# A change to a kernel

A Trainium2 kernel in Tile. Each change is traced through the code before it is run; then its result is given, and at the end why.

## The inputs

From the reference program:

~~~python
D_MODEL = 1024
BATCH = 1
SEQ = 256
DEPTH = 2
HEAD_DIM = 64
N_Q_HEADS = 8
N_KV_HEADS = 2
GQA_GROUPS = N_Q_HEADS // N_KV_HEADS
WINDOW = 128
BLOCK = 128
ATTN_WIDTH = N_Q_HEADS * HEAD_DIM
KV_WIDTH = N_KV_HEADS * HEAD_DIM
POOL_WINDOWS = (2, 4, 8, 16)
N_POOL_GROUPS = len(POOL_WINDOWS)
POOL_WIDTH = D_MODEL - ATTN_WIDTH
POOL_GROUP = POOL_WIDTH // N_POOL_GROUPS
AB_IN_WIDTH = ATTN_WIDTH + 2 * KV_WIDTH + POOL_WIDTH
AB_OUT_WIDTH = ATTN_WIDTH + POOL_WIDTH
RWKV_HEAD = 64
RWKV_HEADS = D_MODEL // RWKV_HEAD
DECAY_LORA = 64
AAA_LORA = 64
GATE_LORA = 128
N_SHIFT_MIX = 6
D_FF = 2816
N_A_LAYERS = (DEPTH + 1) // 2
N_C_LAYERS = DEPTH // 2
RMS_EPS = 1e-6
GN_EPS = 64e-5
kernel_name = "hybrid_swa_pool_rwkv7_macaron"
~~~

The reference program's inputs, by name, type and shape:

~~~text
x: float32 [1, 256, 1024]
ffn_norm: float32 [2, 2, 1024]
ffn_w_gate: float32 [2, 2, 1024, 2816]
ffn_w_up: float32 [2, 2, 1024, 2816]
ffn_w_down: float32 [2, 2, 2816, 1024]
ab_norm: float32 [1, 1024]
ab_w_in: float32 [1, 1024, 1280]
q_norm: float32 [1, 64]
k_norm: float32 [1, 64]
attn_sinks: float32 [1, 8]
pool_w: float32 [1, 4, 128, 128]
pool_scale: float32 [1, 512]
ab_w_out: float32 [1, 1024, 1024]
c_norm: float32 [1, 1024]
c_mu: float32 [1, 6, 1024]
c_w_r: float32 [1, 1024, 1024]
c_w_k: float32 [1, 1024, 1024]
c_w_v: float32 [1, 1024, 1024]
c_w0: float32 [1, 1024]
c_w1: float32 [1, 1024, 64]
c_w2: float32 [1, 64, 1024]
c_a0: float32 [1, 1024]
c_a1: float32 [1, 1024, 64]
c_a2: float32 [1, 64, 1024]
c_g1: float32 [1, 1024, 128]
c_g2: float32 [1, 128, 1024]
c_k_k: float32 [1, 1024]
c_k_a: float32 [1, 1024]
c_r_k: float32 [1, 16, 64]
c_lnx_w: float32 [1, 1024]
c_lnx_b: float32 [1, 1024]
c_w_o: float32 [1, 1024, 1024]
~~~

## The kernel

This version passes the check below.

~~~python
import math
from contextlib import ExitStack
import numpy as np
import concourse.bass as bass
import concourse.tile as tile
from concourse import mybir
F32 = mybir.dt.float32
F32R = mybir.dt.float32r
AF = mybir.ActivationFunctionType
ALU = mybir.AluOpType
AX = mybir.AxisListType
PSUM = bass.MemoryType.PSUM
D = 1024
KT = 8
FF = 2816
NG = 11
C = 64
POOL_EVERY = 100
POOL_C = 2
LAG = 1
PRE = 2
RAW = 6
RING = 3
BIG = 8
TAIL = 3
HEAD = 5
LEVELS = (16, 32)
B = 16
EM05 = math.exp(-0.5)
POOL_WINDOWS = (2, 4, 8, 16)
def shape_constants():
    f = np.float32
    out = {}
    out["ident"] = np.eye(128, dtype=f)
    slopes = 2.0 ** (-8.0 * np.arange(1, 9) / 8)
    qi = np.arange(128)[:, None]
    kj = np.arange(256)[None, :]
    dist = qi - kj + 128
    ok = (dist >= 0) & (dist < 128)
    out["alibi"] = np.stack([np.where(ok, -s * dist, -1e30) for s in slopes], 1).astype(f)
    band = np.zeros((128, 4, 2, 128), f)
    edge = np.zeros((128, 4, 16), f)
    t = np.arange(128)
    for g, w in enumerate(POOL_WINDOWS):
        d = t[None, :] - t[:, None]
        inside = (d >= 0) & (d < w)
        for h in range(2):
            count = np.minimum(t + 1 + 128 * h, w)
            band[:, g, h, :] = inside / count[None, :] - np.eye(128)
        d = t[None, :16] + 128 - t[:, None]
        edge[:, g, :] = ((d >= 0) & (d < w)) / w
    out["band"] = band
    out["edge"] = edge
    s = np.arange(128)[:, None]
    tt = np.arange(128)[None, :]
    same = (s // C) == (tt // C)
    mid = (tt // C) * C + C // 2 - 1
    tri = np.where(same & (s <= tt) & (s > mid), 1.0, 0.0) - np.where(same & (s > tt) & (s <= mid), 1.0, 0.0)
    before = np.zeros((128, 2), f)
    for c in range(2):
        before[c * C:c * C + C // 2, c] = -0.5 * EM05
    out["tri"] = np.concatenate([(0.5 * EM05 * tri).astype(f), before], 1)
    row = np.arange(128)
    si = row[:, None] % C
    ti = np.arange(C)[None, :]
    blk = (row[:, None, None] // C) == np.arange(2)[None, :, None]
    su = si < ti
    iu = si <= ti
    out["centre"] = (np.eye(128) - (row[:, None] // C == row[None, :] // C) / 64.0).astype(f)
    out["m_bd"] = (su[:, None, :] & blk).astype(f)
    out["m_si"] = np.concatenate([su, iu], 1).astype(f)
    out["m_lo"] = np.stack([(si // m % 2 == 1) & (ti // m == si // m - 1) for m in LEVELS], 1).astype(f)
    return out
def lay_out(inp):
    a = {k: np.asarray(v) for k, v in inp.items()}
    o = dict(shape_constants())
    o["x"] = a["x"].reshape(2, 128, D)
    gate = a["ffn_w_gate"].reshape(4, KT // 2, 2, 128, NG, 256)
    up = a["ffn_w_up"].reshape(4, KT // 2, 2, 128, NG, 256)
    gu = np.stack([gate, up], 0)
    o["w_gu"] = np.ascontiguousarray(gu.transpose(1, 5, 2, 4, 3, 0, 6)).reshape(4, NG, 4, 128, 1024)
    o["w_dn"] = np.ascontiguousarray(a["ffn_w_down"]).reshape(4, NG, 2, 128, 1024)
    o["gain"] = np.concatenate([a["ffn_norm"].reshape(4, D), a["ab_norm"], a["c_norm"]], 0)
    w_in = a["ab_w_in"][0]
    qp = np.stack([w_in[:, :512], w_in[:, 768:]], 0).reshape(2, 4, 2, 128, 512)
    o["w_qp"] = np.ascontiguousarray(qp.transpose(0, 1, 3, 2, 4)).reshape(2, 4, 128, 1024)
    kv = w_in[:, 512:768].reshape(2, 4, 128, 256)
    o["w_kv"] = np.ascontiguousarray(kv.transpose(0, 2, 1, 3)).reshape(2, 128, 1024)
    def by_column(w):
        w = w.reshape(-1, 4, 2, 128, 2, 512).transpose(0, 4, 1, 3, 2, 5)
        return np.ascontiguousarray(w).reshape(-1, 2, 4, 128, 1024)
    o["w_out"] = by_column(a["ab_w_out"])
    o["qk_gain"] = np.stack([np.tile(a["q_norm"][0], 2), np.tile(a["k_norm"][0], 2)], 1)
    o["sinks"] = a["attn_sinks"]
    o["pool_w"] = np.ascontiguousarray(a["pool_w"][0].transpose(1, 0, 2))
    o["pool_scale"] = np.ascontiguousarray(a["pool_scale"][0].reshape(4, 128).T)
    w3 = np.stack([a["c_w_k"][0], a["c_w_r"][0], a["c_w_v"][0], a["c_w_o"][0]], 0)
    o["w_rkvo"] = by_column(w3)
    o["mu"] = np.ascontiguousarray(a["c_mu"][0].reshape(6, 8, 128).transpose(2, 0, 1))
    l1 = np.concatenate([a["c_w1"][0], a["c_a1"][0]], 1).reshape(8, 128, 128)
    o["lora_wa"] = np.ascontiguousarray(l1.transpose(1, 0, 2)).reshape(128, 1024)
    o["lora_g"] = np.ascontiguousarray(a["c_g1"][0].reshape(8, 128, 128).transpose(1, 0, 2)).reshape(128, 1024)
    z = np.zeros((63, D), np.float32)
    o["lora_w2"] = np.concatenate([a["c_w2"][0], a["c_w0"], z], 0)
    o["lora_a2"] = np.concatenate([a["c_a2"][0], a["c_a0"], z], 0)
    o["lora_g2"] = a["c_g2"][0]
    o["chan"] = np.stack([a["c_k_k"][0], a["c_k_a"][0], a["c_r_k"][0].reshape(D), a["c_lnx_w"][0], a["c_lnx_b"][0]], 0)
    return {k: np.ascontiguousarray(v) for k, v in o.items()}
def bc(ap, axis, n):
    a = ap.unsqueeze(axis)
    shape = list(a.shape)
    shape[axis] = n
    return a.broadcast_to(shape)
class Trunk:
    def __init__(self, ctx, tc, A, out, dbg=None):
        self.tc, self.nc, self.A, self.out, self.dbg = tc, tc.nc, A, out, dbg
        self.nsplit = 0
        nc = self.nc
        P = lambda name, **k: ctx.enter_context(tc.tile_pool(name=name, **k))
        self.keep = P("keep", bufs=1)
        self.ring = P("ring", bufs=4)
        self.act = P("act", bufs=2)
        self.one = P("one", bufs=1)
        self.small = P("small", bufs=2)
        self.ps = P("ps", bufs=2, space=PSUM)
        self.dram = P("dram", bufs=2, space=bass.MemoryType.DRAM)
        self.constants()
    def mixer_pool(self, name):
        self.mix = ExitStack()
        self.mx = self.mix.enter_context(self.tc.tile_pool(name=name, bufs=1))
        self.msmall = self.mix.enter_context(self.tc.tile_pool(name=name + "s", bufs=2))
    def mixer_free(self):
        self.mix.close()
    def const(self, name, shape, src=None, eng=None, pool=None):
        t = (pool or self.keep).tile(shape, F32, name=name)
        (eng or self.nc.scalar).dma_start(out=t, in_=src if src is not None else self.A[name])
        return t
    def constants(self):
        nc, A = self.nc, self.A
        self.X = []
        for h in range(2):
            t = self.keep.tile([128, D], F32, name=f"x{h}")
            nc.sync.dma_start(out=t, in_=A["x"][h])
            self.X.append(t)
        self.ident = self.const("ident", [128, 128])
        self.mhalf = self.keep.tile([128, 8], F32, name="mhalf")
        nc.gpsimd.memset(self.mhalf, -0.5)
    def raw(self, src):
        t = self.ring.tile([128, 1024], F32, name="raw", bufs=RAW)
        self.nc.sync.dma_start(out=t, in_=src)
        return t
    def split(self, src):
        nc = self.nc
        raw = self.raw(src)
        ring, bufs = self.rings[self.nsplit % len(self.rings)]
        hi = ring.tile([128, 1024], F32R, name="whi", bufs=bufs)
        lo = ring.tile([128, 1024], F32R, name="wlo", bufs=bufs)
        nc.scalar.copy(out=hi, in_=raw)
        self.nsplit += 1
        if self.nsplit % self.pool_every == 0:
            nc.gpsimd.tensor_tensor(out=lo, in0=raw, in1=hi.bitcast(F32), op=ALU.subtract)
        else:
            nc.vector.tensor_tensor(out=lo, in0=raw, in1=hi.bitcast(F32), op=ALU.subtract)
        return hi, lo
    def mm3(self, out, xh, xl, wh, wl, start, stop):
        mm = self.nc.tensor.matmul
        mm(out, xh, wh, start=start, stop=False)
        mm(out, xh, wl, start=False, stop=False)
        mm(out, xl, wh, start=False, stop=stop)
    def rstd(self, ss, n, scale, eps, name, clamp=None):
        nc = self.nc
        r = (self.small if n == 1 else self.msmall).tile([128, n], F32, name=name)
        if clamp is None:
            nc.gpsimd.tensor_scalar(out=r, in0=ss, scalar1=scale, scalar2=eps, op0=ALU.mult, op1=ALU.add)
        else:
            nc.vector.tensor_scalar(out=r, in0=ss, scalar1=clamp, scalar2=None, op0=ALU.max)
        nc.gpsimd.tensor_tensor(out=r, in0=r, in1=self.mhalf[:, :n], op=ALU.pow)
        return r
    def norm_T(self, h, gi, consume):
        nc = self.nc
        ss = self.small.tile([128, 2], F32, name="ss")
        hn = []
        for b in range(2):
            hn.append(self.one.tile([128, 512], F32, name="hn", bufs=3))
            nc.scalar.activation(out=hn[b], in_=self.X[h][:, b * 512:(b + 1) * 512], func=AF.Square,
                                 accum_out=ss[:, b:b + 1])
        nc.gpsimd.tensor_tensor(out=ss[:, 0:1], in0=ss[:, 0:1], in1=ss[:, 1:2], op=ALU.add)
        r = self.rstd(ss[:, 0:1], 1, 1.0 / D, 1e-6, "rs")
        for b in range(2):
            s = slice(b * 512, (b + 1) * 512)
            gain = self.row(self.A["gain"][gi, s], "gain")
            nc.vector.scalar_tensor_tensor(out=hn[b], in0=self.X[h][:, s], scalar=r, in1=gain,
                                           op0=ALU.mult, op1=ALU.mult)
            ps = self.ps.tile([128, 4, 128], F32, name=f"acc{h}{b}", bufs=1)
            for i in range(4):
                nc.tensor.transpose(ps[:, i, :], hn[b][:, i * 128:(i + 1) * 128], self.ident)
            consume(b, ps)
    def xt_tiles(self, h):
        def part(n):
            t = [self.one.tile([128, 4, 128], F32R, name=f"{n}{h}{b}") for b in range(2)]
            f = lambda k: t[k // 4][:, k % 4, :]
            f.tiles = t
            return f
        return part("xh"), part("xl")
    def hilo(self, src, hi, lo):
        self.nc.scalar.copy(out=hi, in_=src)
        self.nc.vector.tensor_tensor(out=lo, in0=src, in1=hi.bitcast(F32), op=ALU.subtract)
    def norm_split(self, h, gi):
        xh, xl = self.xt_tiles(h)
        def consume(b, ps):
            self.hilo(ps, xh.tiles[b], xl.tiles[b])
        self.norm_T(h, gi, consume)
        return xh, xl
    def acc_tile(self, h):
        return [self.ps.tile([128, 512], F32, name=f"acc{h}{c}", bufs=1) for c in range(2)]
    def ffn_begin(self, st, h, f):
        st[h] = dict(f=f, x=self.norm_split(h, f), acc=None, n=0)
    def ffn_weights(self, f, g):
        A = self.A
        return ([self.split(A["w_gu"][f, g, p]) for p in range(4)],
                [self.split(A["w_dn"][f, g, p]) for p in range(2)])
    def ffn_unit(self, st, h, w):
        nc = self.nc
        wgu, wdn = w
        s_ = st[h]
        xh, xl = s_["x"]
        gu = self.ps.tile([128, 512], F32, name="gu")
        for k in range(KT):
            wh, wl = wgu[k // 2]
            s = slice(k % 2 * 512, k % 2 * 512 + 512)
            self.mm3(gu, xh(k), xl(k), wh[:, s], wl[:, s], k == 0, k == KT - 1)
        t = self.act.tile([128, 256], F32, name="t")
        nc.scalar.activation(out=t, in_=gu[:, :256], func=AF.Tanh, scale=0.5)
        nc.vector.scalar_tensor_tensor(out=t, in0=t, scalar=1.0, in1=gu[:, :256], op0=ALU.add, op1=ALU.mult)
        nc.vector.tensor_tensor(out=t, in0=t, in1=gu[:, 256:], op=ALU.mult)
        ps = self.ps.tile([128, 2, 128], F32, name="tp", bufs=1)
        for j in range(2):
            nc.tensor.transpose(ps[:, j, :], t[:, j * 128:(j + 1) * 128], self.ident)
        ah = self.act.tile([128, 2, 128], F32R, name="ah")
        al = self.act.tile([128, 2, 128], F32R, name="al")
        self.hilo(ps, ah, al)
        if s_["acc"] is None:
            s_["acc"] = self.acc_tile(h)
        n = s_["n"]
        for j in range(2):
            wh, wl = wdn[j]
            for c in range(2):
                s = slice(c * 512, (c + 1) * 512)
                self.mm3(s_["acc"][c], ah[:, j, :], al[:, j, :], wh[:, s], wl[:, s],
                         n == 0 and j == 0, n == NG - 1 and j == 1)
        s_["n"] += 1
    def ffn_end(self, st, h):
        nc = self.nc
        assert st[h]["n"] == NG
        for c in range(2):
            s = slice(c * 512, (c + 1) * 512)
            nc.vector.scalar_tensor_tensor(out=self.X[h][:, s], in0=st[h]["acc"][c], scalar=0.25,
                                           in1=self.X[h][:, s], op0=ALU.mult, op1=ALU.add)
    def add_acc(self, h, acc):
        for c in range(2):
            s = slice(c * 512, (c + 1) * 512)
            self.nc.vector.tensor_tensor(out=self.X[h][:, s], in0=acc[c], in1=self.X[h][:, s], op=ALU.add)
    def project(self, src, xs, accs, done=None):
        for c in range(2):
            for p in range(4):
                wh, wl = self.split(src[c, p])
                for (xh, xl), acc in zip(xs, accs):
                    for j in range(2):
                        k, s = 2 * p + j, slice(j * 512, (j + 1) * 512)
                        self.mm3(acc[c], xh(k), xl(k), wh[:, s], wl[:, s], k == 0, k == 7)
            if done:
                done(c)
    def ab_setup(self):
        nc, A = self.nc, self.A
        s = self.ab = {}
        self.mixer_pool("ab")
        s["kbd"] = self.mx.tile([128, 2, 2, 256], F32, name="kbd")
        nc.gpsimd.memset(s["kbd"], 0.0)
        s["qkg"] = self.const("qk_gain", [128, 2], pool=self.mx)
        s["sink"] = self.mx.tile([128, 8], F32, name="sink")
        nc.scalar.dma_start(out=s["sink"], in_=A["sinks"][0].partition_broadcast(128))
        s["ps"] = self.const("pool_scale", [128, 4], pool=self.mx)
        s["edge"] = self.const("edge", [128, 4, 16], pool=self.mx)
        s["v"] = [self.mx.tile([128, 2, 64], F32, name=f"v{h}") for h in range(2)]
        s["p"] = [self.mx.tile([128, 512], F32, name=f"p{h}") for h in range(2)]
    def ab_in(self, halves):
        nc, A = self.nc, self.A
        st = {}
        for h in halves:
            st[h] = dict(x=self.norm_split(h, 4), acc=self.acc_tile(h))
        for c in range(2):
            for p in range(4):
                wh, wl = self.split(A["w_qp"][c, p])
                for h in halves:
                    xh, xl = st[h]["x"]
                    for j in range(2):
                        k, s = 2 * p + j, slice(j * 512, (j + 1) * 512)
                        self.mm3(st[h]["acc"][c], xh(k), xl(k),
                                 wh[:, s], wl[:, s], k == 0, k == 7)
        for h in halves:
            st[h]["kv"] = self.ps.tile([128, 256], F32, name="gu")
        for p in range(2):
            wh, wl = self.split(A["w_kv"][p])
            for h in halves:
                xh, xl = st[h]["x"]
                for j in range(4):
                    k, s = 4 * p + j, slice(j * 256, (j + 1) * 256)
                    self.mm3(st[h]["kv"], xh(k), xl(k), wh[:, s], wl[:, s], k == 0, k == 7)
        return st
    def ab_mix(self, h, st):
        nc, A, ab = self.nc, self.A, self.ab
        acc, kv = st["acc"], st["kv"]
        one, small = self.mx, self.msmall
        v, pz, kbd = ab["v"][h], ab["p"][h], ab["kbd"]
        bank = self.banks(("ms", f"acc{h}0"))
        tk = small.tile([128, 128], F32, name="tk", bufs=1)
        nc.scalar.activation(out=tk, in_=kv[:, :128], func=AF.Square)
        sk = small.tile([128, 2], F32, name="sk")
        nc.vector.tensor_reduce(out=sk, in_=tk.rearrange("p (a b) -> p a b", a=2), axis=AX.X, op=ALU.add)
        rk = self.rstd(sk, 2, 1.0 / 64, 1e-6, "rk")
        kd = one.tile([128, 2, 2, 64], F32, name="kd")
        nc.vector.tensor_tensor(out=kd, in0=bc(kv[:, :128].rearrange("p (a b) -> p a b", a=2), 2, 2),
                                in1=bc(bc(rk, 2, 2), 3, 64), op=ALU.mult)
        nc.scalar.copy(out=v, in_=kv[:, 128:].rearrange("p (a b) -> p a b", a=2))
        kps = bank([128, 2, 128])
        for a in range(2):
            nc.tensor.transpose(kps[:, a, :], kd[:, a].rearrange("p a b -> p (a b)"), self.ident)
        for b in range(2):
            r = slice(64 * b, 64 * b + 64)
            nc.scalar.activation(out=kbd[r, :, b, 128 * h:128 * h + 128], in_=kps[r], func=AF.Copy,
                                 scale=ab["qkg"][r, 1:2])
        tq = one.tile([128, 512], F32, name="tq")
        nc.scalar.activation(out=tq, in_=acc[0], func=AF.Square)
        sq = small.tile([128, 8], F32, name="sq")
        nc.vector.tensor_reduce(out=sq, in_=tq.rearrange("p (a b) -> p a b", a=8), axis=AX.X, op=ALU.add)
        rq = self.rstd(sq, 8, 1.0 / 64, 1e-6, "rq")
        nc.vector.tensor_tensor(out=tq.rearrange("p (a b) -> p a b", a=8),
                                in0=acc[0].rearrange("p (a b) -> p a b", a=8), in1=bc(rq, 2, 64), op=ALU.mult)
        qps = bank([128, 4, 128])
        for i in range(4):
            nc.tensor.transpose(qps[:, i, :], tq[:, i * 128:(i + 1) * 128], self.ident)
        qT = one.tile([128, 4, 128], F32, name="qT")
        nc.scalar.activation(out=qT, in_=qps, func=AF.Copy, scale=ab["qkg"][:, 0:1])
        nc.scalar.copy(out=pz, in_=acc[1])
        k0 = 0 if h else 128
        nk = 256 - k0
        s = one.tile([128, 8, nk], F32, name="s")
        mx = small.tile([128, 8], F32, name="mx")
        for i in range(4):
            bias = one.tile([128, 2, nk], F32, name="bias", bufs=2)
            nc.scalar.dma_start(out=bias, in_=A["alibi"][:, 2 * i:2 * i + 2, k0:])
            sps = bank([128, 2, nk])
            nc.tensor.matmul(sps, qT[:, i, :], kbd[:, i // 2, :, 0:nk], start=True, stop=True)
            nc.vector.scalar_tensor_tensor(out=s[:, 2 * i:2 * i + 2, :], in0=sps, scalar=0.125, in1=bias,
                                           op0=ALU.mult, op1=ALU.add)
            nc.vector.tensor_reduce(out=mx[:, 2 * i:2 * i + 2], in_=s[:, 2 * i:2 * i + 2, :], axis=AX.X, op=ALU.max)
        nc.vector.tensor_tensor(out=mx, in0=mx, in1=ab["sink"], op=ALU.max)
        nm = small.tile([128, 8], F32, name="nm")
        nc.vector.tensor_scalar(out=nm, in0=mx, scalar1=-1.0, scalar2=None, op0=ALU.mult)
        es = small.tile([128, 8], F32, name="es")
        nc.vector.tensor_tensor(out=es, in0=ab["sink"], in1=mx, op=ALU.subtract)
        nc.scalar.activation(out=es, in_=es, func=AF.Exp)
        den = small.tile([128, 8], F32, name="den")
        for i in range(8):
            nc.scalar.activation(out=s[:, i, :], in_=s[:, i, :], func=AF.Exp, bias=nm[:, i:i + 1],
                                 accum_out=den[:, i:i + 1])
        nc.vector.tensor_tensor(out=den, in0=den, in1=es, op=ALU.add)
        rden = small.tile([128, 8], F32, name="rden")
        nc.vector.reciprocal(out=rden, in_=den)
        nb = nk // 128
        pT = one.tile([128, nb, 8, 128], F32, name="pT")
        for b in range(nb):
            for q in range(2):
                tp = bank([128, 4, 128])
                for i in range(4):
                    nc.tensor.transpose(tp[:, i, :], s[:, 4 * q + i, b * 128:(b + 1) * 128], self.ident)
                if q:
                    nc.scalar.copy(out=pT[:, b, 4 * q:4 * q + 4, :], in_=tp)
                else:
                    nc.vector.tensor_copy(out=pT[:, b, 4 * q:4 * q + 4, :], in_=tp)
        ops = bank([128, 8, 64])
        for i in range(8):
            for b in range(nb):
                vv = ab["v"][h - nb + 1 + b]
                nc.tensor.matmul(ops[:, i, :], pT[:, b, i, :], vv[:, i // 4, :], start=b == 0, stop=b == nb - 1)
        o = one.tile([128, 512], F32, name="tq")
        nc.vector.tensor_tensor(out=o.rearrange("p (a b) -> p a b", a=8), in0=ops, in1=bc(rden, 2, 64), op=ALU.mult)
        mh, ml = self.xt_tiles(h)
        tp = bank([128, 4, 128])
        for i in range(4):
            nc.tensor.transpose(tp[:, i, :], o[:, i * 128:(i + 1) * 128], self.ident)
        self.hilo(tp, mh.tiles[0], ml.tiles[0])
        band = one.tile([128, 4, 128], F32, name="band")
        nc.scalar.dma_start(out=band, in_=A["band"][:, :, h, :])
        pw = one.tile([128, 4, 128], F32, name="pw")
        nc.scalar.dma_start(out=pw, in_=A["pool_w"])
        pp = bank([128, 4, 128])
        for g in range(4):
            cs = slice(g * 128, (g + 1) * 128)
            nc.tensor.matmul(pp[:, g, :], pz[:, cs], band[:, g, :], start=True, stop=h == 0)
            if h:
                nc.tensor.matmul(pp[:, g, 0:16], ab["p"][0][:, cs], ab["edge"][:, g, :], start=False, stop=True)
        mp = one.tile([128, 4, 128], F32, name="mp")
        nc.scalar.copy(out=mp, in_=pp)
        po = bank([128, 4, 128])
        for g in range(4):
            nc.tensor.matmul(po[:, g, :], pw[:, g, :], mp[:, g, :], start=True, stop=True)
        nc.vector.tensor_tensor(out=mp, in0=po, in1=bc(ab["ps"], 2, 128), op=ALU.mult)
        self.hilo(mp, mh.tiles[1], ml.tiles[1])
        return mh, ml
    def ab_out(self, halves, xs):
        accs = [self.acc_tile(h) for h in halves]
        self.project(self.A["w_out"][0], xs, accs)
        for h, acc in zip(halves, accs):
            self.add_acc(h, acc)
    def c_setup(self):
        nc, A = self.nc, self.A
        s = self.cs = {}
        self.mixer_pool("c")
        s["mu"] = self.const("mu", [128, 6, 8], pool=self.mx)
        for n, shp in (("tri", [128, 130]), ("m_bd", [128, 2, 64]), ("centre", [128, 128]), ("m_si", [128, 128]), ("m_lo", [128, 2, 64])):
            s[n] = self.const(n, shp, pool=self.mx)
        s["hprev"] = self.mx.tile([128, 8], F32, name="hprev")
        nc.gpsimd.memset(s["hprev"], 0.0)
        for n in ("bd0", "bd1"):
            s[n] = self.mx.tile([128, 8, 2, 128], F32, name=n)
            nc.gpsimd.memset(s[n], 0.0)
        for n in ("ubd", "sbd"):
            s[n] = [self.mx.tile([128, 2, 128], F32, name=f"{n}{i}") for i in range(2)]
            for t in s[n]:
                nc.gpsimd.memset(t, 0.0)
        s["S"] = self.mx.tile([128, 8, 64], F32, name="S")
        s["XL"] = self.mx.tile([128, B, B], F32, name="XL")
        nc.gpsimd.memset(s["XL"], 0.0)
        nc.gpsimd.memset(s["XL"].rearrange("p a b -> p (a b)")[:, ::B + 1], 1.0)
        for n in ("lw", "la"):
            s[n] = self.mx.tile([128, 128], F32, name=n)
            nc.gpsimd.memset(s[n], 0.0)
            nc.gpsimd.memset(s[n][64:65, :], 1.0)
    def c_in(self, h):
        nc, A, cs, one = self.nc, self.A, self.cs, self.mx
        st = {}
        hT = one.tile([128, 8, 129], F32, name="hT")
        nc.gpsimd.tensor_copy(out=hT[:, :, 0:1], in_=cs["hprev"].unsqueeze(2))
        def consume(b, ps):
            nc.scalar.copy(out=hT[:, 4 * b:4 * b + 4, 1:129], in_=ps)
        self.norm_T(h, 5, consume)
        nc.gpsimd.tensor_copy(out=cs["hprev"].unsqueeze(2), in_=hT[:, :, 128:129])
        xx = one.tile([128, 8, 128], F32, name="xx")
        nc.vector.tensor_tensor(out=xx, in0=hT[:, :, 0:128], in1=hT[:, :, 1:129], op=ALU.subtract)
        def lerp(i, b):
            xi = self.one.tile([128, 512], F32, name="hn", bufs=3).rearrange("p (a b) -> p a b", a=4)
            for k in range(4):
                nc.vector.scalar_tensor_tensor(out=xi[:, k, :], in0=xx[:, 4 * b + k, :],
                                               scalar=cs["mu"][:, i, 4 * b + k:4 * b + k + 1],
                                               in1=hT[:, 4 * b + k, 1:129], op0=ALU.mult, op1=ALU.add)
            return xi
        def lora1(l1, i, cols):
            ps = self.ps.tile([128, 128], F32, name=f"acc{h}0", bufs=1)
            for b in range(2):
                xi = lerp(i, b)
                for k in range(4):
                    nc.tensor.matmul(ps[:cols.stop - cols.start], l1[:, 4 * b + k, cols], xi[:, k, :],
                                     start=b == 0 and k == 0, stop=b == 1 and k == 3)
            return ps
        l1 = self.raw(A["lora_wa"]).rearrange("p (k c) -> p k c", k=8)
        for n, i, col, func in (("lw", 1, 0, AF.Tanh), ("la", 4, 64, AF.Copy)):
            ps = lora1(l1, i, slice(col, col + 64))
            nc.scalar.activation(out=cs[n][:64], in_=ps[:64], func=func)
        for j, (n, i) in enumerate((("k", 2), ("r", 0), ("v", 3))):
            xh, xl = self.xt_tiles(h)
            for b in range(2):
                self.hilo(lerp(i, b), xh.tiles[b], xl.tiles[b])
            acc = self.acc_tile(h)
            t = st[n] = one.tile([128, D], F32, name="c_" + n)
            self.project(A["w_rkvo"][j], [(xh, xl)], [acc],
                         lambda c: nc.scalar.activation(out=t[:, c * 512:(c + 1) * 512], in_=acc[c], func=AF.Copy,
                                                        scale=-1.0 if n == "v" else 1.0))
        g1 = self.raw(A["lora_g"]).rearrange("p (k c) -> p k c", k=8)
        ps = lora1(g1, 5, slice(0, 128))
        sg = one.tile([128, 128], F32, name="sg")
        nc.scalar.activation(out=sg, in_=ps, func=AF.Tanh, scale=0.5)
        nc.vector.tensor_scalar(out=sg, in0=sg, scalar1=0.5, scalar2=0.5, op0=ALU.mult, op1=ALU.add)
        st["sg"] = sg
        return st
    def lora2(self, n, G):
        t = self.mx.tile([128, 512], F32, name="l2", bufs=2)
        self.nc.sync.dma_start(out=t, in_=self.A[n][:, G * 512:(G + 1) * 512])
        return t
    def row(self, src, name="row"):
        t = self.one.tile([128, 512], F32, name=name, bufs=2 if name == "row" else 1)
        self.nc.scalar.dma_start(out=t, in_=src.partition_broadcast(128))
        return t
    def chan(self, i, G):
        return self.row(self.A["chan"][i, G * 512:(G + 1) * 512])
    def banks(self, names):
        turn = [0]
        def bank(shape):
            turn[0] += 1
            n = names[turn[0] % len(names)]
            return self.ps.tile(shape, F32, name=n, bufs=1)
        return bank
    def pool_mult(self, out, a, b):
        self.nc.gpsimd.tensor_tensor(out=out, in0=a, in1=b, op=ALU.mult)
    def tmp(self):
        return self.mx.tile([128, 512], F32, name="tmp", bufs=4)
    def turn(self, bank, src, n=4):
        ps = bank([128, n, 128])
        for i in range(n):
            self.nc.tensor.transpose(ps[:, i, :], src[:, i, :], self.ident)
        return ps
    def c_core(self, h, st):
        one = self.mx
        bank = st["bank"] = self.banks(("ms", f"acc{h}0", f"acc{h}1"))
        for n, shp in (("AR", [128, 8, 2, 128]), ("KK", [128, 8, 2, 192]), ("BB", [128, 8, 2, 128])):
            st[n] = one.tile(shp, F32, name=n)
        st["abt"] = one.tile([128, 8, 2, 2, 64], F32, name="abt")
        st["Pe"] = self.msmall.tile([128, 8, 2, 2], F32, name="Pe", bufs=2)
        for G in range(2):
            self.c_prep(h, G, st)
            self.c_gram(h, G, st)
        nc, cs = self.nc, self.cs
        v5 = st["v"].rearrange("p (a b c) -> p a b c", a=8, b=2)
        for c in range(2):
            for b in range(2):
                rs = slice(64 * b, 64 * b + 64)
                nc.scalar.dma_start(out=cs["bd1"][rs, :, c, rs], in_=v5[64 * c:64 * c + 64, :, b, :])
        for G in range(2):
            col = slice(G * 512, (G + 1) * 512)
            nc.gpsimd.tensor_tensor(out=st["v"][:, col].rearrange("p (a b) -> p a b", a=8),
                                    in0=st["v"][:, col].rearrange("p (a b) -> p a b", a=8),
                                    in1=bc(st[f"bs{G}"], 2, 64), op=ALU.mult)
        self.c_inverse(h, st)
        st["yT"] = one.tile([128, 8, 2, 64], F32, name="abt")
        for c in range(2):
            for q in range(4):
                self.c_chunk(h, c, q, st)
        for G in range(2):
            self.c_post(h, G, st)
    def c_prep(self, h, G, st):
        nc, A, cs, one, small, tmp, bank = self.nc, self.A, self.cs, self.mx, self.msmall, self.tmp, st["bank"]
        T = nc.vector.tensor_tensor
        col = slice(G * 512, (G + 1) * 512)
        h8 = lambda t: t.rearrange("p (a b) -> p a b", a=8)
        g4 = lambda t: t.rearrange("p (a b) -> p a b", a=4)
        r, k = (st[n][:, col] for n in "rk")
        zw = bank([128, 512])
        nc.tensor.matmul(zw, cs["lw"], self.lora2("lora_w2", G), start=True, stop=True)
        lw = tmp()
        nc.scalar.activation(out=lw, in_=zw, func=AF.Tanh, scale=0.5)
        nc.scalar.activation(out=lw, in_=lw, func=AF.Copy, bias=1.0)
        za = bank([128, 512])
        nc.tensor.matmul(za, cs["la"], self.lora2("lora_a2", G), start=True, stop=True)
        ta = tmp()
        nc.scalar.activation(out=ta, in_=za, func=AF.Tanh, scale=0.5)
        Pt = one.tile([128, 4, 2, 65], F32, name="Pt")
        Pi = one.tile([128, 4, 128], F32, name="Pi")
        Pe = st["Pe"][:, 4 * G:4 * G + 4]
        for e in range(2):
            a = slice(2 * e, 2 * e + 2)
            cps = bank([128, 2, 130])
            for i in range(2):
                nc.tensor.matmul(cps[:, i, :], lw[:, (2 * e + i) * 128:(2 * e + i + 1) * 128], cs["tri"],
                                 start=True, stop=True)
            cv = cps[:, :, :128].rearrange("p a (c t) -> p a c t", c=2)
            nc.scalar.activation(out=Pt[:, a, :, 1:65], in_=cv, func=AF.Exp, scale=-1.0)
            nc.scalar.activation(out=Pt[:, a, :, 0], in_=cps[:, :, 128:130], func=AF.Exp, scale=-1.0)
            nc.scalar.activation(out=Pi[:, a], in_=cps[:, :, :128], func=AF.Exp)
            nc.scalar.activation(out=Pe[:, a, :, 0], in_=cps[:, :, 128:130], func=AF.Exp)
        nc.gpsimd.tensor_copy(out=Pe[:, :, :, 1], in_=Pt[:, :, :, 64])
        kk = tmp()
        self.pool_mult(kk, k, self.chan(0, G))
        sq = tmp()
        nc.scalar.activation(out=sq, in_=kk, func=AF.Square)
        ssk = small.tile([128, 8], F32, name="ssk")
        nc.vector.tensor_reduce(out=ssk, in_=h8(sq), axis=AX.X, op=ALU.add)
        rsk = self.rstd(ssk, 8, None, None, "rsk", clamp=1e-24)
        nc.vector.tensor_scalar(out=rsk, in0=rsk, scalar1=-1.0, scalar2=None, op0=ALU.mult)
        T(out=h8(kk), in0=h8(kk), in1=bc(rsk, 2, 64), op=ALU.mult)
        pk = lambda ps: ps.rearrange("p a (c t) -> p a c t", c=2)
        AR = st["AR"][:, 4 * G:4 * G + 4]
        pkk = self.turn(bank, g4(kk))
        T(out=AR[:, :, :, 0:64], in0=pk(pkk), in1=Pt[:, :, :, 0:64], op=ALU.mult)
        pr = self.turn(bank, g4(r))
        T(out=AR[:, :, :, 64:128], in0=pk(pr), in1=Pt[:, :, :, 1:65], op=ALU.mult)
        nc.scalar.activation(out=ta, in_=ta, func=AF.Copy, scale=-0.5, bias=-0.5)
        b = tmp()
        self.pool_mult(b, kk, ta)
        nc.vector.scalar_tensor_tensor(out=ta, in0=ta, scalar=1.0, in1=self.chan(1, G), op0=ALU.add, op1=ALU.mult)
        nc.vector.scalar_tensor_tensor(out=ta, in0=ta, scalar=-1.0, in1=k, op0=ALU.add, op1=ALU.mult)
        for src, dst in ((b, "bd0"), (ta, "bd1")):
            ps = self.turn(bank, g4(src))
            for rs in (slice(0, 64), slice(64, 128)):
                T(out=cs[dst][rs, 4 * G:4 * G + 4, :, rs], in0=pk(ps)[rs], in1=pk(Pi)[rs], op=ALU.mult)
        sq = tmp()
        self.pool_mult(sq, r, self.chan(2, G))
        self.pool_mult(sq, sq, ta)
        bs = st[f"bs{G}"] = small.tile([128, 8], F32, name=f"bs{G}", bufs=1)
        nc.vector.tensor_reduce(out=bs, in_=h8(sq), axis=AX.X, op=ALU.add)
    def c_gram(self, h, G, st):
        nc, cs, bank = self.nc, self.cs, st["bank"]
        T = nc.vector.tensor_tensor
        g = slice(4 * G, 4 * G + 4)
        AR, KK, BB, abt = st["AR"], st["KK"], st["BB"], st["abt"]
        for c in range(2):
            gp = bank([128, 4, 128])
            for i in range(4):
                nc.tensor.matmul(gp[:, i, :], cs["bd0"][:, 4 * G + i, c, :], AR[:, 4 * G + i, c, :],
                                 start=True, stop=True)
            T(out=abt[:, g, c], in0=bc(gp[:, :, 0:64], 2, 2), in1=bc(cs["m_bd"], 1, 4), op=ALU.mult)
            T(out=BB[:, g, c, 0:64], in0=gp[:, :, 64:128], in1=bc(cs["m_si"][:, 64:128], 1, 4), op=ALU.mult)
            gp = bank([128, 4, 128])
            for i in range(4):
                nc.tensor.matmul(gp[:, i, :], cs["bd1"][:, 4 * G + i, c, :], AR[:, 4 * G + i, c, :],
                                 start=True, stop=True)
            T(out=KK[:, g, c, 0:128], in0=gp, in1=bc(cs["m_si"], 1, 4), op=ALU.mult)
            if h == 1 and c == 1:
                continue
            for n, dst, o in (("bd0", BB, 64), ("bd1", KK, 128)):
                ps = self.turn(bank, cs[n][:, g, c])
                for rs in (slice(0, 64), slice(64, 128)):
                    nc.scalar.copy(out=dst[rs, g, c, o:o + 64], in_=ps[rs, :, rs])
    def c_inverse(self, h, st):
        nc, cs, one, bank = self.nc, self.cs, self.mx, st["bank"]
        T = nc.vector.tensor_tensor
        abt, XL, xtbd = st["abt"], cs["XL"], cs["bd0"]
        n = C // B
        ds = self.dram.tile([2 * n, 16, B, B], F32, name="ds")
        a5 = abt.rearrange("p a c b t -> p (a c) b t")
        for i in range(2 * n):
            b, k = divmod(i, n)
            (nc.sync, nc.scalar)[i % 2].dma_start(out=ds[i].rearrange("g s t -> s g t"),
                                                  in_=a5[B * i:B * i + B, :, b, B * k:B * k + B])
        L = self.tmp()[:, :B * B].rearrange("p (a b) -> p a b", a=B)
        nc.sync.dma_start(out=L, in_=ds.rearrange("i g s t -> (i g) s t"))
        H = B // 2
        L4, X4 = (t.rearrange("p (d a) b -> p d a b", d=2) for t in (L, XL))
        for t in range(1, H):
            pr = self.tmp().rearrange("p (a b c) -> p a b c", a=H, b=H)
            for d in range(2):
                o = d * H
                T(out=pr[:, d, :t, :t], in0=bc(L[:, o:o + t, o + t], 1, t),
                  in1=XL[:, o:o + t, o:o + t].rearrange("p s i -> p i s"), op=ALU.mult)
            for d in range(2):
                o = d * H
                nc.vector.tensor_reduce(out=XL[:, o + t, o:o + t], in_=pr[:, d, :t, :t], axis=AX.X, op=ALU.add)
        pr = self.tmp().rearrange("p (a b c) -> p a b c", a=H, b=H)
        Z = one.tile([128, H, H], F32, name="Z")
        T(out=pr, in0=bc(L[:, 0:H, H:].rearrange("p s t -> p t s"), 2, H),
          in1=bc(XL[:, 0:H, 0:H].rearrange("p s i -> p i s"), 1, H), op=ALU.mult)
        nc.vector.tensor_reduce(out=Z, in_=pr, axis=AX.X, op=ALU.add)
        pr = self.tmp().rearrange("p (a b c) -> p a b c", a=H, b=H)
        T(out=pr, in0=bc(XL[:, H:, H:], 2, H), in1=bc(Z.rearrange("p u i -> p i u"), 1, H), op=ALU.mult)
        nc.vector.tensor_reduce(out=XL[:, H:, 0:H], in_=pr, axis=AX.X, op=ALU.add)
        dx = self.dram.tile([2 * n, 16, B, B], F32, name="dx")
        nc.sync.dma_start(out=dx.rearrange("i g t s -> (i g) t s"), in_=XL)
        X = one.tile([128, 8, 2, 2, 64], F32, name="X")
        nc.gpsimd.memset(X, 0.0)
        x5 = X.rearrange("p a c d s -> p (a c) d s")
        for i in range(2 * n):
            k = i % n
            (nc.sync, nc.scalar)[i % 2].dma_start(out=x5[B * i:B * i + B, :, 0, B * k:B * k + B],
                                                  in_=dx[i].rearrange("g t s -> t g s"))
        def turned(G, c):
            tp = bank([128, 4, 128])
            for i in range(4):
                nc.tensor.transpose(tp[:, i, :], X[:, 4 * G + i, c].rearrange("p a t -> p (a t)"), self.ident)
            for rs in (slice(0, 64), slice(64, 128)):
                nc.scalar.copy(out=xtbd[rs, 4 * G:4 * G + 4, c, rs], in_=tp[rs, :, rs])
        units = [(G, c) for c in range(2) for G in range(2)]
        for G, c in units:
            g = slice(4 * G, 4 * G + 4)
            nc.scalar.copy(out=X[:, g, c, 1, :], in_=X[:, g, c, 0, :])
            turned(G, c)
        for l in range(len(LEVELS)):
            for G, c in units:
                g = slice(4 * G, 4 * G + 4)
                gp = bank([128, 4, 64])
                for i in range(4):
                    nc.tensor.matmul(gp[:, i, :], abt[:, 4 * G + i, c].rearrange("p a t -> p (a t)"),
                                     X[:, 4 * G + i, c, 0, :], start=True, stop=True)
                gst = one.tile([128, 4, 64], F32, name="gst", bufs=2)
                T(out=gst, in0=gp, in1=bc(cs["m_lo"][:, l], 1, 4), op=ALU.mult)
                xp = bank([128, 4, 64])
                for i in range(4):
                    nc.tensor.matmul(xp[:, i, :], xtbd[:, 4 * G + i, c, :], gst[:, i, :], start=True, stop=True)
                T(out=X[:, g, c], in0=bc(xp, 2, 2), in1=X[:, g, c], op=ALU.add)
                turned(G, c)
    def c_chunk(self, h, c, q, st):
        nc, cs, one, small, bank = self.nc, self.cs, self.mx, self.msmall, st["bank"]
        T = nc.vector.tensor_tensor
        mm = nc.tensor.matmul
        first, last = h == 0 and c == 0, h == 1 and c == 1
        halves = (slice(0, 64), slice(64, 128))
        p2 = slice(2 * q, 2 * q + 2)
        AR, KK, BB, Pe, S = st["AR"], st["KK"], st["BB"], st["Pe"], cs["S"]
        ubd, sbd = cs["ubd"][q % 2], cs["sbd"][q % 2]
        if not first:
            fac = small.tile([128, 2], F32, name="fac")
            carry = Pe[:, p2, 0, 1] if c else cs["carry"][:, p2, 1, 1]
            nc.gpsimd.tensor_tensor(out=fac, in0=carry, in1=Pe[:, p2, c, 0], op=ALU.mult)
            for rs in halves:
                T(out=sbd[rs, :, rs], in0=S[rs, p2], in1=bc(fac[rs], 2, 64), op=ALU.mult)
        nk = 128 if last else 192
        wys = bank([128, 2, nk])
        for i in range(2):
            mm(wys[:, i, :], cs["bd1"][:, 2 * q + i, c, :], KK[:, 2 * q + i, c, :nk], start=True, stop=first)
            if not first:
                mm(wys[:, i, :128], sbd[:, i, :], AR[:, 2 * q + i, c, :], start=False, stop=True)
        wd = one.tile([128, 2, 2, 64], F32, name="dup", bufs=3)
        nc.scalar.copy(out=wd, in_=bc(wys[:, :, 0:64], 2, 2))
        ys = one.tile([128, 2, nk - 64], F32, name="ys", bufs=2)
        nc.scalar.copy(out=ys, in_=wys[:, :, 64:])
        tp = self.turn(bank, wd.rearrange("p a b t -> p a (b t)"), 2)
        W = one.tile([128, 2, 64], F32, name="W", bufs=2)
        for rs in halves:
            nc.scalar.copy(out=W[rs], in_=tp[rs, :, rs])
        up = bank([128, 2, 64])
        for i in range(2):
            mm(up[:, i, :], cs["bd0"][:, 2 * q + i, c, :], W[:, i, :], start=True, stop=True)
        nc.vector.tensor_copy(out=ubd[halves[0], :, halves[0]], in_=up[halves[0]])
        nc.scalar.copy(out=ubd[halves[1], :, halves[1]], in_=up[halves[1]])
        yp = bank([128, 2, nk - 64])
        for i in range(2):
            mm(yp[:, i, :], ubd[:, i, :], BB[:, 2 * q + i, c, :nk - 64], start=True, stop=True)
        if not last:
            sd = one.tile([128, 2, 2, 64], F32, name="dup", bufs=3)
            T(out=sd, in0=bc(yp[:, :, 64:128], 2, 2), in1=bc(ys[:, :, 64:128], 2, 2), op=ALU.add)
            tp = self.turn(bank, sd.rearrange("p a b t -> p a (b t)"), 2)
            for rs in halves:
                if first:
                    nc.vector.tensor_copy(out=S[rs, p2], in_=tp[rs, :, rs])
                else:
                    T(out=S[rs, p2], in0=tp[rs, :, rs], in1=sbd[rs, :, rs], op=ALU.add)
        T(out=st["yT"][:, p2, c, :], in0=yp[:, :, 0:64], in1=ys[:, :, 0:64], op=ALU.add)
        if c == 1:
            cs["carry"] = Pe
    def c_post(self, h, G, st):
        nc, one, small, tmp, bank = self.nc, self.mx, self.msmall, self.tmp, st["bank"]
        T = nc.vector.tensor_tensor
        col = slice(G * 512, (G + 1) * 512)
        h8 = lambda t: t.rearrange("p (a b) -> p a b", a=8)
        yp = bank([128, 4, 128])
        for i in range(4):
            nc.tensor.matmul(yp[:, i, :], st["yT"][:, 4 * G + i].rearrange("p c t -> p (c t)"), self.cs["centre"],
                             start=True, stop=True)
        yf = yp.rearrange("p a b -> p (a b)")
        sq = tmp()
        nc.scalar.activation(out=sq, in_=yf, func=AF.Square)
        y = tmp()
        T(out=y, in0=yf, in1=self.chan(3, G), op=ALU.mult)
        var = small.tile([128, 8], F32, name="var")
        nc.vector.tensor_reduce(out=var, in_=h8(sq), axis=AX.X, op=ALU.add)
        rv = self.rstd(var, 8, 1.0 / 64, 64e-5, "rv")
        bon = st["v"][:, col]
        nc.gpsimd.tensor_tensor(out=bon, in0=bon, in1=self.chan(4, G), op=ALU.add)
        T(out=h8(y), in0=h8(y), in1=bc(rv, 2, 64), op=ALU.mult)
        T(out=y, in0=y, in1=bon, op=ALU.add)
        gp = bank([128, 512])
        nc.tensor.matmul(gp, st["sg"], self.lora2("lora_g2", G), start=True, stop=True)
        T(out=y, in0=gp, in1=y, op=ALU.mult)
        if "y" not in st:
            st["y"] = self.xt_tiles(h)
        yh, yl = st["y"]
        ps = self.turn(bank, y.rearrange("p (a b) -> p a b", a=4))
        self.hilo(ps, yh.tiles[G], yl.tiles[G])
    def c_out(self, h, st):
        acc = self.acc_tile(h)
        self.project(self.A["w_rkvo"][3], [st["y"]], [acc])
        self.add_acc(h, acc)
    def store(self, h):
        self.nc.sync.dma_start(out=self.out[h], in_=self.X[h])
def trunk(tc, A, out, stop=None):
    with ExitStack() as ctx:
        t = Trunk(ctx, tc, A, out)
        run = stop if stop is not None else list(range(6))
        ab, c = 1 in run, 4 in run
        def big_ring():
            t.big = tc.tile_pool(name="ra", bufs=BIG)
            p = t.big.__enter__()
            t.rings = [(t.ring, RING), (p, BIG), (p, BIG)]
            t.pool_every = POOL_EVERY
        def small_ring():
            t.big.__exit__(None, None, None)
            t.rings = [(t.ring, RING)]
            t.pool_every = POOL_C
        def together(f, st, groups, finish0=True, finish1=True):
            w, n = {}, len(groups)
            for i in range(n + LAG):
                if i < n:
                    w[i] = t.ffn_weights(f, groups[i])
                    t.ffn_unit(st, 0, w[i])
                if i == n - 1 and finish0:
                    t.ffn_end(st, 0)
                if i >= LAG:
                    t.ffn_unit(st, 1, w.pop(i - LAG))
            if finish1:
                t.ffn_end(st, 1)
        def alone(f, st, h, groups):
            for g in groups:
                t.ffn_unit(st, h, t.ffn_weights(f, g))
        def ffn(f):
            st = {}
            for h in range(2):
                t.ffn_begin(st, h, f)
            together(f, st, list(range(NG)))
        every = list(range(NG))
        big_ring()
        if 0 in run:
            ffn(0)
        if ab:
            t.ab_setup()
            st = t.ab_in((0, 1))
            xs = [t.ab_mix(h, st[h]) for h in range(2)]
            t.ab_out((0, 1), xs)
            t.mixer_free()
        if 2 in run:
            ffn(1)
        if not c:
            for f in (2, 3):
                if f + (f > 0) + (f > 2) in run:
                    ffn(f)
        else:
            s2 = {}
            if 3 in run:
                for h in range(2):
                    t.ffn_begin(s2, h, 2)
                together(2, s2, every[:NG - TAIL], False, False)
                alone(2, s2, 0, every[NG - TAIL:])
                t.ffn_end(s2, 0)
            small_ring()
            t.c_setup()
            if 3 in run:
                alone(2, s2, 1, every[NG - TAIL:NG - TAIL + PRE])
            c0 = t.c_in(0)
            t.c_core(0, c0)
            if 3 in run:
                alone(2, s2, 1, every[NG - TAIL + PRE:])
                t.ffn_end(s2, 1)
            c1 = t.c_in(1)
            t.c_out(0, c0)
            s3 = {}
            if 5 in run:
                t.ffn_begin(s3, 0, 3)
            t.c_core(1, c1)
            if 5 in run:
                alone(3, s3, 0, every[:HEAD])
            t.c_out(1, c1)
            t.mixer_free()
            big_ring()
            if 5 in run:
                t.ffn_begin(s3, 1, 3)
                together(3, s3, every[HEAD:], True, False)
                t.store(0)
                alone(3, s3, 1, every[:HEAD])
                t.ffn_end(s3, 1)
        for h in range(2):
            if not (c and 5 in run and h == 0):
                t.store(h)
        t.big.__exit__(None, None, None)
def kernel(**inputs):
    import concourse.bacc as bacc
    from concourse.bass_utils import run_bass_kernel_spmd
    nc = bacc.Bacc("TRN2", target_bir_lowering=False, num_devices=1)
    arrays = lay_out(inputs)
    A = {k: nc.dram_tensor(k, a.shape, mybir.dt.from_np(a.dtype), kind="ExternalInput").ap()
         for k, a in arrays.items()}
    out = nc.dram_tensor("out", (2, 128, D), F32, kind="ExternalOutput").ap()
    with tile.TileContext(nc) as tc:
        trunk(tc, A, out)
    r = run_bass_kernel_spmd(nc, [arrays], core_ids=[0])
    return np.asarray(r.results[0]["out"]).reshape(1, 256, D)
~~~

## The check

Each version is built for the chip and then run in the instruction-level simulator with its race detector on. The run must end, and the outputs must be finite and agree with the reference within bounds. A version can fail by a data race, a semaphore race, a deadlock, NaN or inf, wrong values, a read of memory that it has not written, or a refusal by the build. The simulator fills memory that was never written with NaN and refuses most reads of bytes that still belong to an earlier tile. Tile gives a tile its slot at its first write; tiles of one tag take their slots in the order in which the code first writes them, while other ready work may be reordered; a deadlock over slots is found when the kernel is built.

## Change 1, to the kernel above

~~~diff
--- before.py
+++ after.py
@@ -24,6 +24,7 @@
 BIG = 8
 TAIL = 3
 HEAD = 5
+HB = 1
 LEVELS = (16, 32)
 B = 16
 EM05 = math.exp(-0.5)
@@ -298,7 +299,7 @@
                         self.mm3(st[h]["acc"][c], xh(k), xl(k),
                                  wh[:, s], wl[:, s], k == 0, k == 7)
         for h in halves:
-            st[h]["kv"] = self.ps.tile([128, 256], F32, name="gu")
+            st[h]["kv"] = self.ps.tile([128, 256], F32, name="ms", bufs=1)
         for p in range(2):
             wh, wl = self.split(A["w_kv"][p])
             for h in halves:
@@ -773,8 +774,6 @@
 def trunk(tc, A, out, stop=None):
     with ExitStack() as ctx:
         t = Trunk(ctx, tc, A, out)
-        run = stop if stop is not None else list(range(6))
-        ab, c = 1 in run, 4 in run
         def big_ring():
             t.big = tc.tile_pool(name="ra", bufs=BIG)
             p = t.big.__enter__()
@@ -784,79 +783,80 @@
             t.big.__exit__(None, None, None)
             t.rings = [(t.ring, RING)]
             t.pool_every = POOL_C
-        def together(f, st, groups, finish0=True, finish1=True):
+        def together(f, st, groups, hook=None):
             w, n = {}, len(groups)
             for i in range(n + LAG):
                 if i < n:
                     w[i] = t.ffn_weights(f, groups[i])
                     t.ffn_unit(st, 0, w[i])
-                if i == n - 1 and finish0:
-                    t.ffn_end(st, 0)
                 if i >= LAG:
                     t.ffn_unit(st, 1, w.pop(i - LAG))
-            if finish1:
-                t.ffn_end(st, 1)
+                if i == n - 1:
+                    yield
+                if i == 5 and hook:
+                    hook()
         def alone(f, st, h, groups):
             for g in groups:
                 t.ffn_unit(st, h, t.ffn_weights(f, g))
-        def ffn(f):
-            st = {}
-            for h in range(2):
-                t.ffn_begin(st, h, f)
-            together(f, st, list(range(NG)))
         every = list(range(NG))
+        S = [{}, {}, {}, {}]
         big_ring()
-        if 0 in run:
-            ffn(0)
-        if ab:
-            t.ab_setup()
-            st = t.ab_in((0, 1))
-            xs = [t.ab_mix(h, st[h]) for h in range(2)]
-            t.ab_out((0, 1), xs)
-            t.mixer_free()
-        if 2 in run:
-            ffn(1)
-        if not c:
-            for f in (2, 3):
-                if f + (f > 0) + (f > 2) in run:
-                    ffn(f)
-        else:
-            s2 = {}
-            if 3 in run:
-                for h in range(2):
-                    t.ffn_begin(s2, h, 2)
-                together(2, s2, every[:NG - TAIL], False, False)
-                alone(2, s2, 0, every[NG - TAIL:])
-                t.ffn_end(s2, 0)
-            small_ring()
-            t.c_setup()
-            if 3 in run:
-                alone(2, s2, 1, every[NG - TAIL:NG - TAIL + PRE])
-            c0 = t.c_in(0)
-            t.c_core(0, c0)
-            if 3 in run:
-                alone(2, s2, 1, every[NG - TAIL + PRE:])
-                t.ffn_end(s2, 1)
-            c1 = t.c_in(1)
-            t.c_out(0, c0)
-            s3 = {}
-            if 5 in run:
-                t.ffn_begin(s3, 0, 3)
-            t.c_core(1, c1)
-            if 5 in run:
-                alone(3, s3, 0, every[:HEAD])
-            t.c_out(1, c1)
-            t.mixer_free()
-            big_ring()
-            if 5 in run:
-                t.ffn_begin(s3, 1, 3)
-                together(3, s3, every[HEAD:], True, False)
-                t.store(0)
-                alone(3, s3, 1, every[:HEAD])
-                t.ffn_end(s3, 1)
         for h in range(2):
-            if not (c and 5 in run and h == 0):
-                t.store(h)
+            t.ffn_begin(S[0], h, 0)
+        rest = together(0, S[0], every, t.ab_setup)
+        next(rest)
+        t.ffn_end(S[0], 0)
+        a0 = t.ab_in((0,))
+        list(rest)
+        t.ffn_end(S[0], 1)
+        m0 = t.ab_mix(0, a0[0])
+        a1 = t.ab_in((1,))
+        t.ab_out((0,), [m0])
+        t.ffn_begin(S[1], 0, 1)
+        m1 = t.ab_mix(1, a1[1])
+        alone(1, S[1], 0, every[:HB])
+        t.ab_out((1,), [m1])
+        t.mixer_free()
+        t.ffn_begin(S[1], 1, 1)
+        rest = together(1, S[1], every[HB:])
+        next(rest)
+        t.ffn_end(S[1], 0)
+        t.ffn_begin(S[2], 0, 2)
+        list(rest)
+        for g in every[:HB]:
+            alone(1, S[1], 1, [g])
+            if g == HB - 1:
+                t.ffn_end(S[1], 1)
+                t.ffn_begin(S[2], 1, 2)
+            alone(2, S[2], 0, [g])
+        list(together(2, S[2], every[HB:NG - TAIL]))
+        alone(2, S[2], 0, every[NG - TAIL:])
+        t.ffn_end(S[2], 0)
+        left = every[NG - TAIL:] + every[:HB]
+        small_ring()
+        t.c_setup()
+        alone(2, S[2], 1, left[:PRE])
+        c0 = t.c_in(0)
+        t.c_core(0, c0)
+        alone(2, S[2], 1, left[PRE:])
+        t.ffn_end(S[2], 1)
+        c1 = t.c_in(1)
+        t.c_out(0, c0)
+        t.ffn_begin(S[3], 0, 3)
+        t.c_core(1, c1)
+        alone(3, S[3], 0, every[:HEAD])
+        t.c_out(1, c1)
+        t.mixer_free()
+        big_ring()
+        t.ffn_begin(S[3], 1, 3)
+        rest = together(3, S[3], every[HEAD:])
+        next(rest)
+        t.ffn_end(S[3], 0)
+        list(rest)
+        t.store(0)
+        alone(3, S[3], 1, every[:HEAD])
+        t.ffn_end(S[3], 1)
+        t.store(1)
         t.big.__exit__(None, None, None)
 def kernel(**inputs):
     import concourse.bacc as bacc
~~~

### Trace

1. The hunks, in order.
 - `HB = 1`: a new module constant, read in `trunk`.
 - `ab_in`: the `kv` tile `[128, 256]` moves from PSUM tag `gu` (2 slots) to tag `ms` with `bufs=1`.
 - `run`, `ab` and `c` go away, and `stop` is left unread.
 - `together` becomes a generator. It loses its `ffn_end` calls, yields at `i == n - 1`, and calls `hook` at `i == 5`.
 - `ffn` is removed. The body of `trunk` is rewritten so that the two halves of FFN 0, the ab mixer, FFN 1 and FFN 2 overlap. It touches tags `acc{h}{c}`, `ms`, `gu`, `tp`, `xh`/`xl`, `whi`/`wlo`, the pool `ab`, and the `S[f][h]["n"]` counts.

2. PSUM total. The tags are `acc00`, `acc01`, `acc10`, `acc11`, `gu` twice, `tp` and `ms`, which makes 8 banks. `ms` already existed with one slot through `banks`, so nothing grows. `kv` holds 256 fp32, 1 KiB, and fits one bank. Its readers are ScalarE and VectorE, and its writer is a matmul. The new operand is legal.

3. Does every generator run to its end? For FFN 0, n = 11 and `i` goes 0..11. At i = 5 the hook opens the `ab` pool. At i = 10, unit(0, group 10) and unit(1, group 9) are traced, then comes the yield, so `next(rest)` covers the hook. `list(rest)` runs i = 11, unit(1, group 10). The FFN 2 call is wrapped in `list(...)`. The FFN 3 call has n = 6, yields at i = 5, and has `hook` None. No call is left unconsumed.

4. Do the counts meet `assert st[h]["n"] == NG` and the flags `n == 0`, `n == NG - 1`?
 - FFN 0: half 0 has 11 at the yield; half 1 has 10, then 11 after `list(rest)`.
 - FFN 1: half 0 gets 1 from `alone(1, S[1], 0, every[:HB])`, then 10 from `every[HB:]`, 11 before its `ffn_end`. Half 1 gets 10, then group 0 from the HB loop, 11. `g == HB - 1` is true at g = 0, so its end and `ffn_begin(S[2], 1, 2)` do run.
 - FFN 2: half 0 gets group 0, then 1..7, then 8..10, 11. Half 1 gets 1..7 (7), and `left = [8, 9, 10, 0]`: two by `PRE`, two after `c_core(0)`, 11.
 - FFN 3: half 0 gets 5 + 6, half 1 gets 6 + 5.
 Each group occurs once per half. The sum over groups does not depend on order beyond rounding, and start and stop follow `n`, not the group number. The counts close.

5. Can `kv` in `ms` block `ab_mix`? `banks(("ms", "acc00"))` raises `turn` to 1 first, so `kps` takes `acc00` and `qps` takes `ms`. `kv` is read by the Square into `tk`, by the `kd` product and by the copy into `v`. All three are traced before `qps`, and none needs a later `ms` tile, so `ms` is freed. `kps` needs the slot of `acc[0]`, whose readers (`func=AF.Square` into `tq` and the `rq` product) stand later in the code. They depend on `acc[0]`, `sq` and `rq`, not on `kps`, so they can be scheduled first. No cycle.

6. Second use of `ms`. In half 0 the bank turns are: `kps` 1, `qps` 2, `sps` 3 to 6, `tp` 7 and 8, `ops` 9, the output transpose 10, `pp` 11, `po` 12. The even ones are `ms`. `a1 = ab_in((1,))` is traced after that, so its `kv` is first written after `po` of half 0 is read. `ab_mix(0)` needs no weight slots and nothing from half 1, so the `w_kv` tiles held meanwhile do not stop it. Next, `m1` reads that `kv` before its own `qps`. Between them `ab_out((0,))` and `ffn_begin(S[1], 0, 1)` use only `acc00` and `acc01`. Closed by the order of the `ms` tiles.

7. Suspended FFN 0 against `ab_in((0,))`: could weight slots deadlock? The 6 splits of group 10 are traced before the yield. `rings` puts one split of three in `ring` (3 slots) and two in `ra` (8 slots), so group 10 holds 2 and 4. The 10 splits of `ab_in` queue behind them. If one must wait for a group 10 slot, the releasing work is `ffn_unit(st, 1, w.pop(10))`. That work needs `gu`, `tp`, `acc10`/`acc11` and `xh1`, none of which `ab_in((0,))` takes now that `kv` is out of `gu`. The releasing work can go ahead of the waiting split, and no cycle forms.

8. `acc` slots. `ffn_end(S[0], 0)` is traced before `ab_in((0,))`, so `acc00` and `acc01` are released before `norm_split(0, 4)` writes them. `acc10` and `acc11` stay with FFN 0 until `ffn_end(S[0], 1)`, and their next user is `ab_in((1,))`, traced afterwards. From `alone(1, S[1], 0, every[:HB])` onward, `acc00` and `acc01` hold an open sum. `m1` banks are `("ms", "acc10")`, and `ab_out((1,))` and `ffn_begin(S[1], 1, 1)` use `acc10`/`acc11`. No later allocation touches the open pair before `ffn_end(S[1], 0)`.

9. Could an interleaved group clear another's bits? The Trainium skill's PSUM page states that a first matmul clears the written bits of its whole 2 KiB bank on the quadrants it writes. Every open sum here has its own bank: `kv` alone in `ms`, each `acc` tile in its own. Interleaving on TensorE therefore leaves the sums whole.

10. `xh`/`xl` slots (one per half). The half 0 sequence is FFN 0, `a0`, `m0`, `S[1][0]`, `S[2][0]`. `m0` is consumed by `ab_out((0,))` before `ffn_begin(S[1], 0, 1)`. `S[2][0]` begins after the last unit of `S[1][0]`. The half 1 sequence is FFN 0, `a1`, `m1`, `S[1][1]`, `S[2][1]`, with the last begun only after `alone(1, S[1], 1, [0])`. Every tile's last reader is traced before the next writer of its tag.

11. Are data read before they are written? `ab_mix(1)` reads `kbd` columns 0:128, `v[0]` and `p[0]`, written by `ab_mix(0)`. Half 0 reads only `kbd[..., 0:128]`, and `kbd` is zeroed in `ab_setup`. `X[0]` takes FFN 0, then `ab_out`, then FFN 1, FFN 2, mixer, FFN 3, in the original sequence; `X[1]` likewise. `hprev`, `S` and `carry` keep their order. `store(0)` follows `ffn_end(S[3], 0)` and `store(1)` follows `ffn_end(S[3], 1)`.

12. Pools. `ra` opens, `ab` opens inside it and closes after `ab_out((1,))`; `ra` closes in `small_ring`, `c` opens and closes, `ra` reopens. This is still last-in first-out. `ab` beside `ra` existed before with the same tiles, so no SBUF sum grows. No removed name (`run`, `ab`, `c`, `s2`, `s3`) is read any more.

13. `nsplit`: the same number of splits is made, and either engine branch of `split` forms the same subtraction from SBUF operands. GpSimd touches no PSUM there.

14. Weighing. No fault was found. The riskiest access is the first write of `kv` of half 1 in the single `ms` slot. It is closed by `m0 = t.ab_mix(0, a0[0])` standing before `a1 = t.ab_in((1,))`, with `ab_mix(0)` needing nothing that `kv` withholds. What remains is an unforeseen slot cycle among the overlapped halves. The forecast is a pass.

Verdict before the run: it passes the check (chance of passing: 91 in 100).

### Result

The version passed the check.

## Why change 1 passed

A near version deadlocked:

~~~text
DeadlockException: Deadlock detected!
Tile bias_1845 (needed by I-1846, InstDMACopy from kernel.py::352) is waiting for a slot of tag 'bias' (without tag= or offset=, a tile's tag is its name) of pool 'ab' (bufs=2); all of that tag's slots are held by bias_1833, bias_1839.
Tile gain_1557 (needed by I-1558, InstDMACopy from kernel.py::493) is waiting for a slot of tag 'gain' (without tag= or offset=, a tile's tag is its name) of pool 'one' (bufs=1); all of that tag's slots are held by gain_1547.
[cut]
~~~

From that version to this one:

~~~diff
--- before.py
+++ after.py
@@ -300,5 +300,5 @@
                                  wh[:, s], wl[:, s], k == 0, k == 7)
         for h in halves:
-            st[h]["kv"] = self.ps.tile([128, 256], F32, name="gu")
+            st[h]["kv"] = self.ps.tile([128, 256], F32, name="ms", bufs=1)
         for p in range(2):
             wh, wl = self.split(A["w_kv"][p])
@@ -790,8 +790,8 @@
                     w[i] = t.ffn_weights(f, groups[i])
                     t.ffn_unit(st, 0, w[i])
+                if i >= LAG:
+                    t.ffn_unit(st, 1, w.pop(i - LAG))
                 if i == n - 1:
                     yield
-                if i >= LAG:
-                    t.ffn_unit(st, 1, w.pop(i - LAG))
                 if i == 5 and hook:
                     hook()
~~~

The riskiest place is the suspended FFN 0, where `ab_in((0,))` is traced between half 1's last units. Two lines protect it: `t.ffn_unit(st, 1, w.pop(i - LAG))` now precedes `yield`, and `kv` has moved from tag `gu` to `ms`.

In the near version the order on `gu` was unit(0, group 10), `kv`, unit(1, group 9). The stated rule is that tiles of one tag are first written in code order. In FFN 0 each group of 6 splits puts two in `ring`, the first and fourth gate/up pairs. Groups 9 and 10 thus want 4 of its 3 slots, so the fourth pair of group 10 waits for unit(1, group 9) to release a slot. That unit's `gu` waits behind `kv`, whose `w_kv` splits queue behind group 10's. The cycle closes.

The cut message names `gain` and `bias`, not `gu` or `ring`. `gain_1557`, waiting on `gain_1547`, is likely the second gain of `norm_split(0, 4)`. Its predecessor cannot be used until `ffn_end(S[0], 0)` updates `X[0]`, and that needs unit(0, group 10). `bias_1845` is likely a downstream wait in `ab_mix`.

In the passing version unit(1, group 9) comes first and `kv` stays off `gu`. Either edit alone was not run.

On a chip. No chip run of this version is shown, and a pass in the simulator leaves that open.

The trace in hindsight. The forecast was right. Step 7 came closest: it saw that half 1's unit can run ahead of a waiting `ab_in` split and that `kv` out of `gu` permits this. It followed only group 10, missing group 9's share of `ring`, and step 14 ranked the `ms` slot above this.

Step 13 is false: "the same number of splits is made". The ab mixer goes from 18 splits to 36, FFN 1 from 66 to 72 and FFN 2 from 84 to 90, which is 30 more. Its other point, that both engine branches form the same subtraction, stands.

The result settles step 14's doubt about a slot cycle for this build. No step rested on left-out lines.

To carry over. When a generator suspends one phase and another is traced into the gap, list every shared tag's first writes in code order and check that no inserted tile waits for weight slots that a later tile of the same tag must release.
